# A change to a kernel

A Trainium2 kernel in Tile. Each change is traced through the code before it is run; then its result is given, and at the end why.

## The inputs

From the reference program:

~~~python
D_MODEL = 1024
BATCH = 1
SEQ = 256
DEPTH = 2
D_MIX = D_MODEL
LRU_WIDTH = D_MIX // 2
LRU_BLOCKS = 8
LRU_BLOCK_W = LRU_WIDTH // LRU_BLOCKS
LRU_C = 8.0
CONV_WIDTH = 4
CONV_PAD = (CONV_WIDTH // 2, CONV_WIDTH - 1 - CONV_WIDTH // 2)
N_HEADS = 8
N_KV_HEADS = 2
KV_GROUP = N_HEADS // N_KV_HEADS
HEAD_DIM = (D_MIX - LRU_WIDTH) // N_HEADS
ATT_WIDTH = N_HEADS * HEAD_DIM
KV_WIDTH = N_KV_HEADS * HEAD_DIM
WINDOW = 128
BLOCK = 128
N_BUCKETS = 32
MAX_DISTANCE = 128
D_FF = ((8 * D_MODEL // 3 + 255) // 256) * 256
FFN_RES = 0.5
EPS = 1e-6
NEG_INF = -1e30
D_IN = 2 * LRU_WIDTH + ATT_WIDTH + 2 * KV_WIDTH
SPLITS = (LRU_WIDTH, 2 * LRU_WIDTH, 2 * LRU_WIDTH + ATT_WIDTH, 2 * LRU_WIDTH + ATT_WIDTH + KV_WIDTH)
kernel_name = 'hymba_style_rglru_swa_macaron_encoder'
~~~

The reference program's inputs, by name, type and shape:

~~~text
x: float32 [1, 256, 1024]
ffn1_norm: float32 [2, 1024]
ffn1_w_gate: float32 [2, 1024, 2816]
ffn1_w_up: float32 [2, 1024, 2816]
ffn1_w_down: float32 [2, 2816, 1024]
mix_norm: float32 [2, 1024]
w_in: float32 [2, 1024, 1792]
conv_w: float32 [2, 4, 512]
conv_b: float32 [2, 512]
lru_w_a: float32 [2, 2, 8, 64, 64]
lru_b_a: float32 [2, 2, 512]
lru_w_x: float32 [2, 2, 8, 64, 64]
lru_b_x: float32 [2, 2, 512]
lru_lambda: float32 [2, 2, 512]
attn_sink: float32 [2, 8]
rel_bias: float32 [32, 8]
lru_out_norm: float32 [2, 512]
attn_out_norm: float32 [2, 512]
w_out: float32 [2, 1024, 1024]
ffn2_norm: float32 [2, 1024]
ffn2_w_gate: float32 [2, 1024, 2816]
ffn2_w_up: float32 [2, 1024, 2816]
ffn2_w_down: float32 [2, 2816, 1024]
final_norm: float32 [1024]
~~~

## The kernel

This version passes the check below. Parts that the changes do not touch are left out, as marked.

~~~python
import math
from contextlib import ExitStack
import concourse.bass as bass
import concourse.tile as tile
from concourse import mybir
from concourse._compat import with_exitstack
F32 = mybir.dt.float32
F32R = mybir.dt.float32r
AF = mybir.ActivationFunctionType
ALU = mybir.AluOpType
PSUM = bass.MemoryType.PSUM
DRAM = bass.MemoryType.DRAM
DEPTH = 2
DM = 1024
KD = DM // 128
DFF = 2816
NM = DFF // 128
T = 256
LW = 512
NT = LW // 128
NH = 8
NKV = 2
EPS = 1e-6
# ... lines 24 to 29 stand in the diff
@with_exitstack
def encoder_kernel(
    ctx: ExitStack,
    tc: tile.TileContext,
    x: bass.AP,
    ffn1_norm: bass.AP,
    ffn1_w_gate: bass.AP,
    ffn1_w_up: bass.AP,
# ... lines 38 to 50 left out
    attn_out_norm: bass.AP,
# ... lines 52 to 60 left out
):
    nc = tc.nc
    pe, act, dve, pool = nc.tensor, nc.scalar, nc.vector, nc.gpsimd
    def P(name, bufs, **kw):
        return ctx.enter_context(tc.tile_pool(name=name, bufs=bufs, **kw))
    const = P("const", 1)
    raw_p = P("raw", RAWS)
    ring_p = P("ring", SLOTS)
    x_p = P("xhl", 1)
    res_p = P("res", 1)
    xn_p = P("xn", 1)
    gain_p = P("gain", 1)
    h_p = P("h", 8)
# ... lines 74 to 87 stand in the diff
    def add_raw(src, shape):
        raws.append((src, shape))
        return len(raws) - 1
    def add_half(name, pieces, form):
        index[name] = len(halves)
        halves.append((name, pieces, form))
    def cols(w, c):
        return add_raw(w[:, c:c + 256].rearrange("(k p) c -> p k c", p=128), "kc")
# ... lines 96 to 101 left out
    def plan_ffn(st, wg, wu, wd):
        def down(p):
            r = rows(wd, p * 256)
            for j in range(2):
                add_half((st, "d", 2 * p + j), [(r, j)], "rc")
        for p in range(NM // 2):
            rg = cols(wg, p * 256)
            ru = cols(wu, p * 256)
            if p == 0:
                for j in range(2):
                    head_half((st, "g", j), rg, j)
                    head_half((st, "u", j), ru, j)
            else:
                for j in range(2):
                    col_half((st, "g", 2 * p + j), rg, j)
                for j in range(2):
                    col_half((st, "u", 2 * p + j), ru, j)
                down(p - 1)
        down(NM // 2 - 1)
    def plan_mix(st, wi, wo):
        def two(name, c, i):
            r = cols(wi, c)
            for j in range(2):
                col_half((st, name, i + j), r, j)
        r = cols(wi, 1536)
        for j in range(2):
            head_half((st, "kv", j), r, j)
        two("xr", 0, 0)
        two("xr", 256, 2)
        two("gt", 512, 0)
        two("gt", 768, 2)
        ra = cols(wi, 1024)
        rb = cols(wi, 1280)
        for i in range(4):
            add_half((st, "q", i), [(ra, i * 64, 0, 64), (rb, i * 64, 64, 64)], "kc")
        for p in range(4):
            r = rows(wo, p * 256)
            for j in range(2):
                add_half((st, "o", 2 * p + j), [(r, j)], "rc")
# ... lines 141 to 145 left out
    for j, (_, pieces, _) in enumerate(halves):
        for pc in pieces:
            last_use[pc[0]] = j
    raw_t = {}
    slot_t = {}
    used = set()
    state = {"raw": 0, "half": 0, "freed": 0}
    def load_raw():
        r = state["raw"]
# ... lines 155 to 157 left out
        t = raw_p.tile([128, 2048], F32, tag="raw", name="raw")
        if shape == "kc":
            v = t.rearrange("p (k c) -> p k c", k=KD)
# ... lines 161 to 163 left out
        if r < 2:
            if r == 1:
                for j in range(2):
                    for q in range(2):
                        vv, ss = raw_t[q]
                        nc.sync.dma_start(out=vv[:, 4 * j:4 * j + 4, :], in_=ss[:, 4 * j:4 * j + 4, :])
# ... lines 170 to 173 left out
        state["raw"] = r + 1
    def prep_one():
        j = state["half"]
        name, pieces, form = halves[j]
        for pc in pieces:
            while state["raw"] <= pc[0]:
                load_raw()
        wh = ring_p.tile([128, 1024], F32R, tag="wh", name="wh")
        wl = ring_p.tile([128, 1024], F32R, tag="wl", name="wl")
        for pc in pieces:
            v = raw_t[pc[0]][0]
            if form == "kc":
                _, c, d, n = pc
                src = v[:, :, c:c + n]
                h3 = wh.rearrange("p (k c) -> p k c", k=KD)[:, :, d:d + n]
                l3 = wl.rearrange("p (k c) -> p k c", k=KD)[:, :, d:d + n]
            elif form == "kh":
                src = v[:, 4 * pc[1]:4 * pc[1] + 4, :]
                h3, l3 = (w.rearrange("p (k c) -> p k c", k=4) for w in (wh, wl))
            else:
                src = v[:, pc[1], :]
                h3, l3 = wh, wl
            act.activation(out=h3, in_=src, func=AF.Copy)
            dve.tensor_sub(out=l3, in0=src, in1=h3.bitcast(F32))
        slot_t[name] = (wh, wl)
        state["half"] = j + 1
        for pc in pieces:
# ... lines 201 to 213 stand in the diff
    eye_t = const.tile([128, 128], F32, name="eye_t")
    half_t = const.tile([128, 1], F32, name="half_t")
    ones_t = const.tile([128, 1], F32, name="ones_t")
    xt = [res_p.tile([128, DM], F32, name=f"x{t}", tag=f"x{t}") for t in range(2)]
    par = const.tile([128, NT, N_ROWS], F32, name="par")
    hba = const.tile([128, NT, 4], F32, name="hba")
    hbx = const.tile([128, NT, 4], F32, name="hbx")
    s_pos = const.tile([128, NT, 4], F32, name="s_pos")
    s_neg = const.tile([128, NT, 4], F32, name="s_neg")
    bias_t = const.tile([128, NH, 384], F32, name="bias_t")
    sink_t = const.tile([128, DEPTH, NH], F32, name="sink_t")
    gw = const.tile([128, 2, 2, NT, 128], F32, name="gw")
    xr_t = const.tile([128, NT, T + 4], F32, name="xr_t")
    gains = []
    for l in range(DEPTH):
        gains += [ffn1_norm[l], mix_norm[l], ffn2_norm[l]]
    gains.append(final_norm)
    gain_t = {}
# ... lines 232 to 238 stand in the diff
            for d in range(2):
                for e in range(2):
                    pool.dma_start(
                        out=gw[64 * e:64 * e + 64, a, d, :, 64 * e:64 * e + 64],
                        in_=w[l, d].rearrange("(t e) c o -> e c t o", e=2)[e],
                    )
    def two_k(name):
        return a_p.tile([128, 512], F32, tag="a", name=name)
    def load_x(t):
        for hf in range(2):
            sl = slice(hf * 512, hf * 512 + 512)
# ... lines 250 to 255 stand in the diff
        nc.scalar.dma_start(out=eye_t, in_=eye)
        gain_t[0] = g
    def setup_params():
        rows_t = two_k("rows_t")[:N_ROWS, :]
        srcs = [(R_CONVW, conv_w.rearrange("l j c -> (l j) c")), (R_CONVB, conv_b),
                (R_BA, lru_b_a.rearrange("l d c -> (l d) c")), (R_BX, lru_b_x.rearrange("l d c -> (l d) c")),
                (R_LAM, lru_lambda.rearrange("l d c -> (l d) c")), (R_GREC, lru_out_norm)]
        for r, s in srcs:
            pool.dma_start(out=rows_t[r:r + s.shape[0], :], in_=s)
        pool.dma_start(out=sink_t, in_=attn_sink.partition_broadcast(128))
        rb = mix_p.tile([33, NH], F32, tag="rb", name="rb")
        oh = two_k("oh")[:33, :]
# ... lines 268 to 285 stand in the diff
        ld = dram.tile([NH, 512], F32, name="ld")
        lb = dram.tile([NH, 128, 512], F32, name="lb")
        pool.dma_start(out=ld[:, :], in_=line)
        pool.dma_start(out=lb[:, :, :], in_=ld[:, :].rearrange("h (o c) -> h o c", o=1).to_broadcast([NH, 128, 512]))
        base = lb[:, :, :]
        pool.dma_start(out=bias_t, in_=bass.AP(base.tensor, base.offset + 127, [[511, 128], [128 * 512, NH], [1, 384]]))
        dve.tensor_scalar(hba, par[:, :, R_BA:R_BA + 4], 0.5, None, ALU.mult)
        dve.tensor_scalar(hbx, par[:, :, R_BX:R_BX + 4], 0.5, None, ALU.mult)
        lam = par[:, :, R_LAM:R_LAM + 4]
        t = {n: mix_p.tile([128, NT, 4], F32, tag="sp_" + n, name="sp_" + n) for n in ("p", "n", "w", "w2", "y")}
        dve.tensor_scalar(t["n"], lam, -1.0, 0.0, ALU.mult, ALU.max)
        dve.tensor_scalar(t["y"], lam, 0.0, None, ALU.max)
        dve.tensor_tensor(out=t["y"], in0=t["y"], in1=t["n"], op=ALU.add)
        act.activation(out=t["y"], in_=t["y"], func=AF.Exp, scale=-1.0 / 16)
        for _ in range(4):
            dve.tensor_tensor(out=t["y"], in0=t["y"], in1=t["y"], op=ALU.mult)
        dve.tensor_scalar(t["w"], t["y"], 2.0, None, ALU.add)
        dve.reciprocal(out=t["w"], in_=t["w"])
        dve.tensor_tensor(out=t["w"], in0=t["w"], in1=t["y"], op=ALU.mult)
        dve.tensor_tensor(out=t["w2"], in0=t["w"], in1=t["w"], op=ALU.mult)
        dve.tensor_scalar(t["p"], t["w2"], 1.0 / 17, None, ALU.mult)
        for k in range(7, 0, -1):
            dve.scalar_tensor_tensor(out=t["p"], in0=t["p"], scalar=1.0 / (2 * k + 1), in1=t["w2"], op0=ALU.add, op1=ALU.mult)
        dve.scalar_tensor_tensor(out=t["p"], in0=t["p"], scalar=1.0, in1=t["w"], op0=ALU.add, op1=ALU.mult)
        dve.scalar_tensor_tensor(out=t["p"], in0=t["p"], scalar=2.0, in1=t["n"], op0=ALU.mult, op1=ALU.add)
        dve.tensor_scalar(s_pos, t["p"], 4.0, None, ALU.mult)
        dve.tensor_scalar(s_neg, t["p"], -4.0, None, ALU.mult)
    xn_t = {}
    late_setup = []
    cur = {}
    def rstd_of(ss, n):
        st = st_p.tile([128, 2], F32, tag="rstd", name="rstd")
        if n == 2:
            dve.tensor_scalar(st[:, 0:1], ss[:, 0:1], ss[:, 1:2], EPS, ALU.add, ALU.add)
        else:
# ... lines 321 to 334 stand in the diff
            dve.scalar_tensor_tensor(out=xn[:, sl], in0=xt[t][:, sl], scalar=r, in1=gain_t[gi][:, sl],
# ... lines 336 to 342 stand in the diff
    def split_T(src, t, pname, dst):
        ps = bank(pname)
        for j in range(4):
            pe.transpose(ps[:, j * 128:(j + 1) * 128], src[:, j * 128:(j + 1) * 128], eye_t)
        for src, xh, xl in dst(ps):
            act.activation(out=xh, in_=src, func=AF.Copy)
            dve.tensor_sub(out=xl, in0=src, in1=xh.bitcast(F32))
    def transposes(t):
        if t == 0:
            new_x()
        xn = xn_t.pop(t)
        ts_ = slice(t * 128, (t + 1) * 128)
        parts = []
        for hf in range(2):
            ps = bank("ab"[t])
            for j in range(4):
                k = hf * 4 + j
                pe.transpose(ps[:, j * 128:(j + 1) * 128], xn[:, k * 128:(k + 1) * 128], eye_t)
                if j % 2:
                    p3 = ps[:, (j - 1) * 128:(j + 1) * 128].rearrange("p (k c) -> p k c", k=2)
                    parts.append((p3, cur["h"][:, k - 1:k + 1, ts_], cur["l"][:, k - 1:k + 1, ts_]))
        for p3, xh, xl in parts:
            act.activation(out=xh, in_=p3, func=AF.Copy)
        for p3, xh, xl in parts:
            dve.tensor_sub(out=xl, in0=p3, in1=xh.bitcast(F32))
    def natural(outs, ws, t):
        ts_ = slice(t * 128, (t + 1) * 128)
        xh, xl = cur["h"], cur["l"]
        for p in range(2):
            for k in range(KD):
                for dst, w in zip(outs, ws):
                    wh, wl = w[k // 4]
                    c = slice((k % 4) * 256, (k % 4) * 256 + 256)
                    if p == 0:
                        pe.matmul(dst, xh[:, k, ts_], wh[:, c], start=(k == 0), stop=False)
                        pe.matmul(dst, xh[:, k, ts_], wl[:, c], start=False, stop=False)
                    else:
                        pe.matmul(dst, xl[:, k, ts_], wh[:, c], start=False, stop=(k == KD - 1))
    def proj(dst, w, t0, t1):
        wh, wl = w
        xh, xl = cur["h"], cur["l"]
        for k in range(KD):
            ks = slice(k * 128, (k + 1) * 128)
            pe.matmul(dst, wh[:, ks], xh[:, k, t0:t1], start=(k == 0), stop=False)
            pe.matmul(dst, wh[:, ks], xl[:, k, t0:t1], start=False, stop=False)
            pe.matmul(dst, wl[:, ks], xh[:, k, t0:t1], start=False, stop=(k == KD - 1))
    def stream(acc, ah, al, w, t, hfs, first, last):
        wh, wl = w
        ts_ = slice(t * 128, (t + 1) * 128)
        for hf in hfs:
            cs = slice(hf * 512, hf * 512 + 512)
# ... lines 394 to 434 stand in the diff
                    pe.transpose(ps[:, c:c + 128], hn_t[t][:, m * 128:(m + 1) * 128], eye_t)
            for m in range(2):
                split_h(m, ps[:, m * T:(m + 1) * T])
        def gated(g, u):
            th = ep_p.tile([128, T], F32, tag="th", name="th")
            hf = ep_p.tile([128, T], F32, tag="hf", name="hf")
            act.activation(out=th, in_=g, func=AF.Tanh, scale=0.5)
            dve.scalar_tensor_tensor(out=hf, in0=th, scalar=1.0, in1=g, op0=ALU.add, op1=ALU.mult)
            dve.tensor_tensor(out=hf, in0=hf, in1=u, op=ALU.mult)
            return hf
        def split_h(m, src):
            hh = h_p.tile([128, T], F32R, tag="hh", name="hh")
            hl = h_p.tile([128, T], F32R, tag="hl", name="hl")
            act.activation(out=hh, in_=src, func=AF.Copy)
            dve.tensor_sub(out=hl, in0=src, in1=hh.bitcast(F32))
# ... lines 450 to 459 stand in the diff
            ps = gu_ps.pop(m)
            split_h(m, gated(ps[:, 0:T], ps[:, T:2 * T]))
        def dn(m, t, hfs, fin):
# ... lines 463 to 469 stand in the diff
        def tail(t, part):
            ms = range(NM - TAIL, NM)
# ... lines 472 to 491 stand in the diff
                gu(m, 0, T, True)
                epilogue(m)
                if m == HEAD:
                    head_end()
                if st == (0, 0):
                    if m == 4:
                        late_setup.append(setup_params())
                    if m == 9:
                        setup_params2(*late_setup.pop())
                while nd <= m - LAG and nd < NM - TAIL and m > HEAD:
# ... lines 502 to 508 stand in the diff
        ps_x = {}
        xc_t, ge_t, a_t, yh_t, yl_t = {}, {}, {}, {}, {}
        q_t = mix_p.tile([128, NT, T], F32, tag="q", name="q_t")
        k_t = mix_p.tile([128, T], F32, tag="k", name="k_t")
        kv_t = mix_p.tile([128, 2, 256], F32, tag="kv", name="kv_t")
        w_t = [w_p.tile([128, 4, T], F32, tag="w", name="w_t") for _ in range(2)]
# ... lines 515 to 548 stand in the diff
            o = xc_t[c] = h_p.tile([128, T], F32R, tag="hh", name="xc").bitcast(F32)
# ... lines 550 to 580 stand in the diff
            act.activation(out=g, in_=ps, func=AF.Copy)
            act.activation(out=x2, in_=ps, func=AF.Square)
            dve.tensor_scalar(x2, x2, 0.044715, 1.0, ALU.mult, ALU.add)
            dve.tensor_tensor(out=x2, in0=x2, in1=g, op=ALU.mult)
            act.activation(out=x2, in_=x2, func=AF.Tanh, scale=math.sqrt(2.0 / math.pi))
            dve.scalar_tensor_tensor(out=g, in0=x2, scalar=1.0, in1=g, op0=ALU.add, op1=ALU.mult)
        def y_rec(c):
            g = ge_t[c]
            hs = i_t[:, 2 * c, :]
            dve.tensor_tensor(out=hs, in0=hs, in1=i_t[:, 2 * c + 1, :], op=ALU.add)
            dve.scalar_tensor_tensor(out=hs, in0=hs, scalar=0.5, in1=g, op0=ALU.mult, op1=ALU.mult)
            gr = par[:, c, R_GREC + l:R_GREC + l + 1]
            yh = yh_t[c] = h_p.tile([128, T], F32R, tag="hh", name="yh")
            yl_t[c] = h_p.tile([128, T], F32R, tag="hl", name="yl")
# ... lines 595 to 601 stand in the diff
            for b in range(2):
                for e in range(2):
                    es = slice(64 * e, 64 * e + 64)
                    pe.matmul(banks[e][:, b * T:(b + 1) * T], q_t[es, i, b * 128:(b + 1) * 128], k_t[es, :],
                              start=True, stop=True)
# ... lines 607 to 613 stand in the diff
                    dve.tensor_tensor_reduce(
                        pr[e][:, b, :], banks[e][:, b * T:(b + 1) * T], bias_t[:, h, 128 * (1 - b):128 * (1 - b) + T],
                        1.0, sink_t[:, l, h:h + 1], ALU.add, ALU.max, mx[:, 2 * e + b:2 * e + b + 1])
                dve.tensor_scalar(nm[:, 2 * e:2 * e + 2], mx[:, 2 * e:2 * e + 2], -1.0, None, ALU.mult)
                for b in range(2):
                    act.activation(out=pr[e][:, b, :], in_=pr[e][:, b, :], func=AF.Exp,
                                   bias=nm[:, 2 * e + b:2 * e + b + 1], accum_out=sm[:, e, b:b + 1])
            stat[i] = (pr, nm, sm)
        den_t = mix_p.tile([128, 2, NH], F32, tag="den", name="den_t")
        po = {}
        def att_pt(i):
            pr = stat[i][0]
            for e in range(2):
                ps = bank("b")
                for kb in range(2):
                    for b in range(2):
                        c = kb * T + b * 128
                        pe.transpose(ps[:, c:c + 128], pr[e][:, b, kb * 128:(kb + 1) * 128], eye_t)
                pt = late["pt"][:, e, :]
                act.activation(out=pt, in_=ps, func=AF.Copy)
        def att_pv(i):
            _, nm, sm = stat.pop(i)
            if not po:
                for b in range(2):
                    po[b] = bank("a")
            for e in range(2):
                h = i + 4 * e
                pt = late["pt"][:, e, :]
                for b in range(2):
                    for kb in range(2):
                        c = kb * T + b * 128
                        pe.matmul(po[b][:, h * 64:(h + 1) * 64], pt[:, c:c + 128], kv_t[:, kb, 128 + e * 64:128 + (e + 1) * 64],
                                  start=(kb == 0), stop=(kb == 1))
                se = st_p.tile([128, 2], F32, tag="se", name="se")
                act.activation(out=se, in_=nm[:, 2 * e:2 * e + 2], func=AF.Exp, bias=sink_t[:, l, h:h + 1])
                dve.tensor_tensor(out=den_t[:, :, h], in0=se, in1=sm[:, e, :], op=ALU.add)
# ... lines 650 to 656 stand in the diff
            ss = st_p.tile([128, 2], F32, tag="ss", name="ss")
            act.activation(out=late["pt"][:, t, :], in_=o, func=AF.Square, scale=1.0 / math.sqrt(LW), accum_out=ss[:, 0:1])
            r = rstd_of(ss, 1)
            dve.scalar_tensor_tensor(out=o, in0=o, scalar=r, in1=ga_t, op0=ALU.mult, op1=ALU.mult)
# ... lines 661 to 670 stand in the diff
            for hf in range(2):
                sl = slice(hf * 512, hf * 512 + 512)
                dve.scalar_tensor_tensor(out=xt[t][:, sl], in0=acc_r[t][hf], scalar=rr[t], in1=xt[t][:, sl],
                                         op0=ALU.mult, op1=ALU.add)
# ... lines 675 to 790 stand in the diff
            n = s + 1
            if n == 3 * DEPTH:
                boundary(tail, evac, n, None, last=True)
                break
            stages.append(mix(n // 3) if n % 3 == 1 else ffn((n // 3, n % 3), None))
            boundary(tail, evac, n, stages[n][0])
_INS = ['x', 'ffn1_norm', 'ffn1_w_gate', 'ffn1_w_up', 'ffn1_w_down', 'mix_norm', 'w_in', 'conv_w', 'conv_b',
        'lru_w_a', 'lru_b_a', 'lru_w_x', 'lru_b_x', 'lru_lambda', 'attn_sink', 'rel_bias', 'lru_out_norm',
        'attn_out_norm', 'w_out', 'ffn2_norm', 'ffn2_w_gate', 'ffn2_w_up', 'ffn2_w_down', 'final_norm']
_OUTS = [((1, 256, 1024), 'float32')]
def _constants():
# ... lines 802 to 806 left out
    large = 8 + (np.log(nf / np.float32(8)) / np.float32(math.log(16)) * np.float32(8)).astype(np.int32)
# ... lines 808 to 814 left out
def kernel(**inputs):
# ... lines 816 to 823 left out
    for name in _INS + list(consts):
        a = _np.ascontiguousarray(consts[name] if name in consts else inputs[name])
        arrays[f"in_{name}_dram"] = a
        args.append(nc.dram_tensor(f"in_{name}_dram", a.shape, _mybir.dt.from_np(a.dtype), kind="ExternalInput").ap())
    for i, (shape, dtype) in enumerate(_OUTS):
        dt = _mybir.dt.from_np(_np.dtype(dtype))
        args.append(nc.dram_tensor(f"out_{i}_dram", shape, dt, kind="ExternalOutput").ap())
# ... lines 831 to 834 left out
~~~

## The check

Each version is built for the chip and then run in the instruction-level simulator with its race detector on. The run must end, and the outputs must be finite and agree with the reference within bounds. A version can fail by a data race, a semaphore race, a deadlock, NaN or inf, wrong values, a read of memory that it has not written, or a refusal by the build. The simulator fills memory that was never written with NaN and refuses most reads of bytes that still belong to an earlier tile. Tile gives a tile its slot at its first write; tiles of one tag take their slots in the order in which the code first writes them, while other ready work may be reordered; a deadlock over slots is found when the kernel is built.

## Change 1, to the kernel above

~~~diff
--- before.py
+++ after.py
@@ -24,6 +24,8 @@
 SLOTS = 8
 RAWS = 3
 LAG = 2
+AHEAD = 5
+FRONT = 400
 TAIL = 4
 HEAD = 2
 R_CONVW, R_CONVB, R_BA, R_BX, R_LAM, R_GREC, N_ROWS = 0, 8, 10, 14, 18, 22, 24
@@ -74,14 +76,20 @@
     ep_p = P("ep", 2)
     st_p = P("st", 3)
     mix_p = P("mix", 1)
+    pr_p = P("pr", 2)
     a_p = P("a", 4)
     w_p = P("w", 2)
     ps_a = P("ps_a", 2, space=PSUM)
     ps_b = P("ps_b", 2, space=PSUM)
-    ps_g = P("ps_g", 4, space=PSUM)
+    ps_g = P("ps_g", 2, space=PSUM)
+    ps_c = P("ps_c", 2, space=PSUM)
     dram = P("dram", 1, space=DRAM)
     def bank(pool_):
-        return {"a": ps_a, "b": ps_b, "g": ps_g}[pool_].tile([128, 512], F32, tag=pool_, name="ps_" + pool_)
+        if pool_ == "gc":
+            turn.append(turn.pop(0))
+            pool_ = turn[0]
+        return {"a": ps_a, "b": ps_b, "g": ps_g, "c": ps_c}[pool_].tile([128, 512], F32, tag=pool_, name="ps_" + pool_)
+    turn = ["c", "g"]
     halves = []
     index = {}
     raws = []
@@ -201,13 +209,15 @@
             if last_use[pc[0]] == j:
                 del raw_t[pc[0]]
                 load_raw()
-    def pump(limit=99):
-        while limit > 0 and state["half"] < len(halves):
+    def prefetch(target):
+        while state["half"] <= min(target, len(halves) - 1):
             j = state["half"]
             if j >= SLOTS and halves[j - SLOTS][0] not in used:
                 return
             prep_one()
-            limit -= 1
+    def W(*name):
+        prefetch(index[name] + AHEAD)
+        return slot_t[name]
     def done(name):
         used.add(name)
         del slot_t[name]
@@ -232,7 +242,7 @@
     def load_gain(i):
         if i < len(gains):
             g = gain_p.tile([128, DM], F32, tag="g", name="g")
-            pool.dma_start(out=g, in_=gains[i].partition_broadcast(128))
+            nc.sync.dma_start(out=g, in_=gains[i].partition_broadcast(128))
             gain_t[i] = g
     def load_gates(l):
         for a, w in ((0, lru_w_a), (1, lru_w_x)):
@@ -250,6 +260,9 @@
             nc.sync.dma_start(out=xt[t][:, sl], in_=x[0, t * 128:(t + 1) * 128, sl])
     def setup_early():
         dve.memset(half_t, -0.5)
+        dve.memset(ones_t, 1.0)
+        dve.memset(gw, 0.0)
+        dve.memset(xr_t, 0.0)
         load_x(0)
         g = gain_p.tile([128, DM], F32, tag="g", name="g")
         nc.scalar.dma_start(out=g, in_=gains[0].partition_broadcast(128))
@@ -268,18 +281,14 @@
         pool.memset(rb[32:33, :], -1e30)
         pool.dma_start(out=rb[0:32, :], in_=rel_bias)
         pool.dma_start(out=oh, in_=onehot)
-        pool.memset(ones_t, 1.0)
-        pool.memset(gw, 0.0)
-        pool.memset(xr_t, 0.0)
         load_gates(0)
-        load_gain(1)
         return rows_t, rb, oh
     def setup_params2(rows_t, rb, oh):
-        ps = bank("g")
+        ps = bank("gc")
         for c in range(NT):
             pe.transpose(ps[:, c * N_ROWS:(c + 1) * N_ROWS], rows_t[:, c * 128:(c + 1) * 128], eye_t[:N_ROWS, :N_ROWS])
         act.activation(out=par.rearrange("p a b -> p (a b)"), in_=ps[:, :NT * N_ROWS], func=AF.Copy)
-        ps = bank("g")
+        ps = bank("gc")
         pe.matmul(ps[:NH, :], rb, oh, start=True, stop=True)
         line = two_k("line")[:NH, :]
         act.activation(out=line, in_=ps[:NH, :], func=AF.Copy)
@@ -321,14 +330,17 @@
             dve.tensor_scalar(st[:, 0:1], ss[:, 0:1], EPS, None, ALU.add)
         pool.tensor_tensor(out=st[:, 1:2], in0=st[:, 0:1], in1=half_t, op=ALU.pow)
         return st[:, 1:2]
+    ss_t = {}
+    def squares(t, hf):
+        if hf == 0:
+            ss_t[t] = st_p.tile([128, 2], F32, tag="ss", name="ss")
+            xn_t[t] = xn_p.tile([128, DM], F32, tag="xn", name="xn")
+        sl = slice(hf * 512, hf * 512 + 512)
+        act.activation(out=xn_t[t][:, sl], in_=xt[t][:, sl], func=AF.Square,
+                       scale=1.0 / math.sqrt(DM), accum_out=ss_t[t][:, hf:hf + 1])
     def norm(t, gi, dst=None):
-        ss = st_p.tile([128, 2], F32, tag="ss", name="ss")
-        xn = xn_p.tile([128, DM], F32, tag="xn", name="xn")
-        for hf in range(2):
-            sl = slice(hf * 512, hf * 512 + 512)
-            act.activation(out=xn[:, sl], in_=xt[t][:, sl], func=AF.Square,
-                           scale=1.0 / math.sqrt(DM), accum_out=ss[:, hf:hf + 1])
-        r = rstd_of(ss, 2)
+        r = rstd_of(ss_t[t], 2)
+        xn = xn_t[t]
         w = 512 if dst is not None else 256
         for c in range(0, DM, w):
             sl = slice(c, c + w)
@@ -336,7 +348,6 @@
                                      op0=ALU.mult, op1=ALU.mult)
             if dst is not None:
                 nc.sync.dma_start(out=dst[:, sl], in_=xn[:, sl])
-        xn_t[t] = xn
     def new_x():
         cur["h"] = x_p.tile([128, KD, T], F32R, tag="xh", name="xh")
         cur["l"] = x_p.tile([128, KD, T], F32R, tag="xl", name="xl")
@@ -394,41 +405,48 @@
             pe.matmul(acc[hf], ah[:, ts_], wh[:, cs], start=first, stop=False)
             pe.matmul(acc[hf], ah[:, ts_], wl[:, cs], start=False, stop=False)
             pe.matmul(acc[hf], al[:, ts_], wh[:, cs], start=False, stop=last)
+    def front():
+        return tc.high_priority(offset=FRONT)
     def boundary(tail, evac, gi, head, last=False):
-        load_gain(gi)
         tail(0, 0)
-        evac(0)
-        norm(0, gi, out[0, 0:128, :] if last else None)
+        with front():
+            for hf in range(2):
+                evac(0, hf)
+                squares(0, hf)
+            norm(0, gi, out[0, 0:128, :] if last else None)
+        tail(1, 1)
+        with front():
+            evac(1, 0)
+            if not last:
+                transposes(0)
+            squares(1, 0)
+        tail(1, 2)
+        with front():
+            evac(1, 1)
+            squares(1, 1)
+            norm(1, gi, out[0, 128:256, :] if last else None)
         if last:
-            tail(1, 0)
-            evac(1)
-            norm(1, gi, out[0, 128:256, :])
             return
-        tail(1, 1)
-        transposes(0)
-        pump(2)
-        tail(1, 2)
-        evac(1)
-        norm(1, gi)
         head(0)
-        transposes(1)
+        with front():
+            transposes(1)
         head(1)
-        pump()
+        load_gain(gi + 1)
     def ffn(st, acc_done):
         gu_ps = {}
         hh_t = {}
         acc = {}
         hn_t = {}
         def head(t):
-            ps = [bank("g")[:, 0:256] for _ in range(2)]
-            natural(ps, [[slot_t[st, n, j] for j in range(2)] for n in "gu"], t)
+            ps = [bank("gc")[:, 0:256] for _ in range(2)]
+            natural(ps, [[W(st, n, j) for j in range(2)] for n in "gu"], t)
             hn_t[t] = gated(*ps)
             if t == 1:
                 for n in "gu":
                     for j in range(2):
                         done((st, n, j))
         def head_end():
-            ps = bank("g")
+            ps = bank("gc")
             for t in range(2):
                 for m in range(2):
                     c = m * T + t * 128
@@ -450,10 +468,10 @@
             hh_t[m] = (hh, hl)
         def gu(m, t0, t1, fin):
             if m not in gu_ps:
-                gu_ps[m] = bank("g")
+                gu_ps[m] = bank("gc")
             ps = gu_ps[m]
             for nm, c in (("g", 0), ("u", T)):
-                proj(ps[:, c + t0:c + t1], slot_t[st, nm, m], t0, t1)
+                proj(ps[:, c + t0:c + t1], W(st, nm, m), t0, t1)
                 if fin:
                     done((st, nm, m))
         def epilogue(m):
@@ -463,7 +481,7 @@
             if t not in acc:
                 acc[t] = [bank("ab"[t]) for _ in range(2)]
             hh, hl = hh_t[m]
-            stream(acc[t], hh, hl, slot_t[st, "d", m], t, hfs, m == 0, m == NM - 1)
+            stream(acc[t], hh, hl, W(st, "d", m), t, hfs, m == 0, m == NM - 1)
             if fin:
                 done((st, "d", m))
                 del hh_t[m]
@@ -472,20 +490,13 @@
             if part in (0, 1):
                 for m in ms:
                     dn(m, t, (0,), False)
-            if part == 0:
+            if part in (0, 2):
                 for m in ms:
                     dn(m, t, (1,), t == 1)
-            elif part == 1:
-                for m in ms[:2]:
-                    dn(m, t, (1,), t == 1)
-            else:
-                for m in ms[2:]:
-                    dn(m, t, (1,), t == 1)
-        def evac(t):
-            for hf in range(2):
-                sl = slice(hf * 512, hf * 512 + 512)
-                dve.scalar_tensor_tensor(out=xt[t][:, sl], in0=acc[t][hf], scalar=0.25, in1=xt[t][:, sl],
-                                         op0=ALU.mult, op1=ALU.add)
+        def evac(t, hf):
+            sl = slice(hf * 512, hf * 512 + 512)
+            dve.scalar_tensor_tensor(out=xt[t][:, sl], in0=acc[t][hf], scalar=0.25, in1=xt[t][:, sl],
+                                     op0=ALU.mult, op1=ALU.add)
         def body():
             nd = 0
             for m in range(HEAD, NM):
@@ -502,7 +513,6 @@
                     dn(nd, 0, (0, 1), False)
                     dn(nd, 1, (0, 1), True)
                     nd += 1
-                pump()
         return head, body, tail, evac
     def mix(l):
         st = (l, 1)
@@ -515,34 +525,28 @@
         i_t = mix_p.tile([128, 2 * NT, T], F32, tag="i", name="i_t")
         late = {}
         ga_t = mix_p.tile([128, LW], F32, tag="ga", name="ga_t")
-        def two(name, i, t0, t1, fin, tmp):
-            if i // 2 not in tmp:
-                tmp[i // 2] = bank("g")
-            c = (i % 2) * T
-            proj(tmp[i // 2][:, c + t0:c + t1], slot_t[st, name, i], t0, t1)
-            if fin:
-                done((st, name, i))
+        def unit(name, i):
+            ps = bank("gc")[:, 0:T]
+            proj(ps, W(st, name, i), 0, T)
+            done((st, name, i))
+            return ps
         def head(t):
             if t == 0:
-                ps_x["kv"] = bank("g")
+                ps_x["kv"] = bank("gc")
             ps = ps_x["kv"]
-            natural([ps[:, t * 256:t * 256 + 256]], [[slot_t[st, "kv", j] for j in range(2)]], t)
+            natural([ps[:, t * 256:t * 256 + 256]], [[W(st, "kv", j) for j in range(2)]], t)
             if t == 1:
                 for j in range(2):
                     done((st, "kv", j))
                 act.activation(out=kv_t.rearrange("p t c -> p (t c)"), in_=ps, func=AF.Copy)
         def head_end():
-            ps = bank("g")
+            ps = bank("gc")
             for t in range(2):
                 pe.transpose(ps[:, t * 128:(t + 1) * 128], kv_t[:, t, 0:128], eye_t)
             act.activation(out=k_t, in_=ps[:, 0:T], func=AF.Copy)
-        def xr_pair(i):
-            two("xr", i, 0, T, True, ps_x)
-            two("xr", i + 1, 0, T, True, ps_x)
-            act.activation(out=xr_t[:, i:i + 2, 2:2 + T],
-                           in_=ps_x[i // 2].rearrange("p (i c) -> p i c", i=2), func=AF.Copy)
+        def xr(i):
+            act.activation(out=xr_t[:, i, 2:2 + T], in_=unit("xr", i), func=AF.Copy)
             conv(i)
-            conv(i + 1)
         def conv(c):
             w = lambda j: par[:, c, R_CONVW + 4 * l + j:R_CONVW + 4 * l + j + 1]
             b = par[:, c, R_CONVB + l:R_CONVB + l + 1]
@@ -550,31 +554,35 @@
             dve.tensor_scalar(o, xr_t[:, c, 0:T], w(0), b, ALU.mult, ALU.add)
             for j in range(1, 4):
                 dve.scalar_tensor_tensor(out=o, in0=xr_t[:, c, j:j + T], scalar=w(j), in1=o, op0=ALU.mult, op1=ALU.add)
-        def lru_gate(c, d):
-            ps = bank("g")
-            for a in range(2):
-                pe.matmul(ps[:, a * T:(a + 1) * T], gw[:, a, d, c, :], xc_t[c], start=True, stop=True)
-            n = c * 2 + d
-            pc = 2 * l + d
-            if d == 0:
-                a_t[c] = two_k("a_t").rearrange("p (d c) -> p d c", d=2)
-            w, i, a = w_t[n // 4][:, n % 4, :], i_t[:, n, :], a_t[c][:, d, :]
-            act.activation(out=w, in_=ps[:, 0:T], func=AF.Tanh, scale=0.5, bias=hba[:, c, pc:pc + 1])
-            act.activation(out=i, in_=ps[:, T:2 * T], func=AF.Tanh, scale=0.5, bias=hbx[:, c, pc:pc + 1])
-            act.activation(out=a, in_=w, func=AF.Exp, scale=s_neg[:, c, pc:pc + 1], bias=s_neg[:, c, pc:pc + 1])
-            act.activation(out=w, in_=w, func=AF.Tanh, scale=s_pos[:, c, pc:pc + 1], bias=s_pos[:, c, pc:pc + 1])
-            a2 = ep_p.tile([128, T], F32, tag="hf", name="a2")
-            act.activation(out=a2, in_=a, func=AF.Square)
-            dve.scalar_tensor_tensor(out=w, in0=a2, scalar=1.0, in1=w, op0=ALU.add, op1=ALU.mult)
-            dve.scalar_tensor_tensor(out=i, in0=i, scalar=1.0, in1=xc_t[c], op0=ALU.add, op1=ALU.mult)
-        def lru_scan(c, d):
-            n = c * 2 + d
-            w, i, a = w_t[n // 4][:, n % 4, :], i_t[:, n, :], a_t[c][:, d, :]
-            dve.scalar_tensor_tensor(out=i, in0=i, scalar=0.5, in1=w, op0=ALU.mult, op1=ALU.mult)
-            if d == 0:
-                dve.tensor_tensor_scan(i, a, i, 0.0, ALU.mult, ALU.add)
-            else:
-                dve.tensor_tensor_scan(i[:, ::-1], a[:, ::-1], i[:, ::-1], 0.0, ALU.mult, ALU.add)
+        def lru_gate(c):
+            a_t[c] = a_p.tile([128, 2, T], F32, tag="a", name="a_t")
+            w2, i2 = w_t[c // 2][:, 2 * (c % 2):2 * (c % 2) + 2, :], i_t[:, 2 * c:2 * c + 2, :]
+            if "a2" not in late:
+                late["a2"] = xn_p.tile([128, DM], F32, tag="xn", name="a2").rearrange("p (e d c) -> p e d c", e=2, d=2)
+            a2 = late["a2"][:, c % 2]
+            pss = [bank("gc") for _ in range(2)]
+            for d in range(2):
+                for a in range(2):
+                    pe.matmul(pss[d][:, a * T:(a + 1) * T], gw[:, a, d, c, :], xc_t[c], start=True, stop=True)
+            for d in range(2):
+                pc = 2 * l + d
+                ps, w, i, a = pss[d], w2[:, d, :], i2[:, d, :], a_t[c][:, d, :]
+                act.activation(out=w, in_=ps[:, 0:T], func=AF.Tanh, scale=0.5, bias=hba[:, c, pc:pc + 1])
+                act.activation(out=i, in_=ps[:, T:2 * T], func=AF.Tanh, scale=0.5, bias=hbx[:, c, pc:pc + 1])
+                act.activation(out=a, in_=w, func=AF.Exp, scale=s_neg[:, c, pc:pc + 1], bias=s_neg[:, c, pc:pc + 1])
+                act.activation(out=w, in_=w, func=AF.Tanh, scale=s_pos[:, c, pc:pc + 1], bias=s_pos[:, c, pc:pc + 1])
+            act.activation(out=a2, in_=a_t[c], func=AF.Square)
+            dve.scalar_tensor_tensor(out=w2, in0=a2, scalar=1.0, in1=w2, op0=ALU.add, op1=ALU.mult)
+            dve.scalar_tensor_tensor(out=i2, in0=i2, scalar=1.0,
+                                     in1=xc_t[c].rearrange("p (o c) -> p o c", o=1).to_broadcast([128, 2, T]),
+                                     op0=ALU.add, op1=ALU.mult)
+        def lru_scan(c):
+            w2, i2 = w_t[c // 2][:, 2 * (c % 2):2 * (c % 2) + 2, :], i_t[:, 2 * c:2 * c + 2, :]
+            dve.scalar_tensor_tensor(out=i2, in0=i2, scalar=0.5, in1=w2, op0=ALU.mult, op1=ALU.mult)
+            a, i = a_t[c][:, 0, :], i2[:, 0, :]
+            dve.tensor_tensor_scan(i, a, i, 0.0, ALU.mult, ALU.add)
+            a, i = a_t[c][:, 1, :], i2[:, 1, :]
+            dve.tensor_tensor_scan(i[:, ::-1], a[:, ::-1], i[:, ::-1], 0.0, ALU.mult, ALU.add)
         def gelu(c, ps):
             x2 = ep_p.tile([128, T], F32, tag="th", name="x2")
             g = ge_t[c] = h_p.tile([128, T], F32R, tag="hl", name="ge").bitcast(F32)
@@ -595,7 +603,13 @@
             act.activation(out=yh, in_=hs, func=AF.Copy, scale=gr)
             dve.scalar_tensor_tensor(out=yl_t[c], in0=hs, scalar=gr, in1=yh.bitcast(F32),
                                      op0=ALU.mult, op1=ALU.subtract)
-            act.activation(out=late["sq"][:, c, :], in_=hs, func=AF.Square, scale=1.0 / math.sqrt(LW))
+            if c % 2:
+                sq = late["sq"]
+                hp = i_t.rearrange("p (c d) t -> p c d t", d=2)[:, c - 1:c + 1, 0, :]
+                act.activation(out=sq[:, c - 1:c + 1, :], in_=hp, func=AF.Square, scale=1.0 / math.sqrt(LW))
+            if c == 3:
+                dve.tensor_tensor(out=sq[:, 0:2, :], in0=sq[:, 0:2, :], in1=sq[:, 2:4, :], op=ALU.add)
+                dve.tensor_tensor(out=sq[:, 0, :], in0=sq[:, 0, :], in1=sq[:, 1, :], op=ALU.add)
         stat = {}
         def att_logits(i):
             banks = [bank("g") for _ in range(2)]
@@ -607,7 +621,7 @@
             mx = st_p.tile([128, 4], F32, tag="mx", name="mx")
             nm = st_p.tile([128, 4], F32, tag="nm", name="nm")
             sm = st_p.tile([128, 2, 2], F32, tag="sm", name="sm")
-            pr = [two_k("pr").rearrange("p (b c) -> p b c", b=2) for _ in range(2)]
+            pr = [pr_p.tile([128, 2, T], F32, tag=f"pr{e}", name="pr") for e in range(2)]
             for e in range(2):
                 h = i + 4 * e
                 for b in range(2):
@@ -650,7 +664,7 @@
         def att_norm(t):
             rc = st_p.tile([128, NH, 1], F32, tag="rc", name="rc")
             dve.reciprocal(out=rc[:, :, 0], in_=den_t[:, t, :])
-            o = two_k("o")
+            o = late["o"][:, t, :]
             dve.tensor_tensor(out=o.rearrange("p (h d) -> p h d", h=NH),
                               in0=po[t].rearrange("p (h d) -> p h d", h=NH),
                               in1=rc.to_broadcast([128, NH, 64]), op=ALU.mult)
@@ -661,10 +675,11 @@
             return o
         acc_r, acc_a = {}, {}
         rr = {}
-        def rec(t):
-            acc_r[t] = [bank("g") for _ in range(2)]
-            for k in range(4):
-                stream(acc_r[t], yh_t[k], yl_t[k], slot_t[st, "o", k], t, (0, 1), k == 0, k == 3)
+        def rec(t, ks):
+            if t not in acc_r:
+                acc_r[t] = [bank("cg"[t]) for _ in range(2)]
+            for k in ks:
+                stream(acc_r[t], yh_t[k], yl_t[k], W(st, "o", k), t, (0, 1), k == 0, k == 3)
                 if t == 1:
                     done((st, "o", k))
         def rec_evac(t):
@@ -675,116 +690,100 @@
         def rec_stats():
             for t in range(2):
                 ps = bank("b")
-                for c in range(NT):
-                    pe.matmul(ps[:, 0:1], late["sq"][:, c, t * 128:(t + 1) * 128], ones_t, start=(c == 0), stop=(c == NT - 1))
+                pe.matmul(ps[:, 0:1], late["sq"][:, 0, t * 128:(t + 1) * 128], ones_t, start=True, stop=True)
                 rr[t] = rstd_of(ps, 1)
         def att_mm(k, t, hfs, fin):
             if t not in acc_a:
                 acc_a[t] = [bank("ab"[t]) for _ in range(2)]
-            stream(acc_a[t], yh_t[4 + k], yl_t[4 + k], slot_t[st, "o", 4 + k], t, hfs, k == 0, k == 3)
+            stream(acc_a[t], yh_t[4 + k], yl_t[4 + k], W(st, "o", 4 + k), t, hfs, k == 0, k == 3)
             if fin:
                 done((st, "o", 4 + k))
         def tail(t, part):
             if part in (0, 1):
                 for k in range(4):
                     att_mm(k, t, (0,), False)
-            if part == 0:
+            if part in (0, 2):
                 for k in range(4):
                     att_mm(k, t, (1,), t == 1)
-            elif part == 1:
-                for k in range(2):
-                    att_mm(k, t, (1,), t == 1)
-            else:
-                for k in range(2, 4):
-                    att_mm(k, t, (1,), t == 1)
-        def evac(t):
-            for hf in range(2):
-                sl = slice(hf * 512, hf * 512 + 512)
-                dve.tensor_tensor(out=xt[t][:, sl], in0=acc_a[t][hf], in1=xt[t][:, sl], op=ALU.add)
+        def evac(t, hf):
+            sl = slice(hf * 512, hf * 512 + 512)
+            dve.tensor_tensor(out=xt[t][:, sl], in0=acc_a[t][hf], in1=xt[t][:, sl], op=ALU.add)
         def body():
-            pool.dma_start(out=ga_t, in_=attn_out_norm[l].partition_broadcast(128))
-            g_ps, q_ps = {}, {}
+            nc.sync.dma_start(out=ga_t, in_=attn_out_norm[l].partition_broadcast(128))
             def gate(i):
-                two("gt", i, 0, T, True, g_ps)
-                if i % 2:
-                    for j in (i - 1, i):
-                        gelu(j, g_ps[i // 2][:, (j % 2) * T:(j % 2 + 1) * T])
-                pump()
+                gelu(i, unit("gt", i))
             def q(i):
-                two("q", i, 0, T, True, q_ps)
-                if i % 2:
-                    act.activation(out=q_t[:, i - 1:i + 1, :], in_=q_ps[i // 2].rearrange("p (i c) -> p i c", i=2),
-                                   func=AF.Copy, scale=0.125)
-                pump()
-            def lru(c):
-                for d in range(2):
-                    lru_gate(c, d)
-            xr_pair(0)
+                act.activation(out=q_t[:, i, :], in_=unit("q", i), func=AF.Copy, scale=0.125)
+            xr(0)
             head_end()
-            pump()
-            xr_pair(2)
-            pump()
+            for i in range(1, 4):
+                xr(i)
             gate(0)
+            lru_gate(0)
             gate(1)
-            lru(0)
+            lru_gate(1)
+            q(0)
             gate(2)
-            lru(1)
+            lru_gate(2)
+            q(1)
             gate(3)
-            lru(2)
-            q(0)
-            lru(3)
-            q(1)
+            lru_gate(3)
             for w in w_t:
                 act.activation(out=w, in_=w, func=AF.Sqrt)
             if l == 0:
                 load_gates(1)
-            for c in range(2):
-                for d in range(2):
-                    lru_scan(c, d)
+            q(2)
             att_logits(0)
-            q(2)
             q(3)
-            for c in range(2, 4):
-                for d in range(2):
-                    lru_scan(c, d)
-            att_logits(1)
-            late["sq"] = w_p.tile([128, 4, T], F32, tag="w", name="sq")
-            late["pt"] = w_p.tile([128, 4, T], F32, tag="w", name="pt").rearrange("p (e a) c -> p e (a c)", e=2)
+            for c in range(NT):
+                lru_scan(c)
+            t_h = x_p.tile([128, KD, T], F32R, tag="xh", name="t_h").bitcast(F32)
+            t_l = x_p.tile([128, KD, T], F32R, tag="xl", name="t_l").bitcast(F32)
+            late["sq"] = t_h[:, 0:4, :]
+            late["pt"] = t_h[:, 4:8, :].rearrange("p (e a) c -> p e (a c)", e=2)
+            late["o"] = t_l[:, 0:4, :].rearrange("p (e a) c -> p e (a c)", e=2)
             for i in range(4):
                 att_pt(i)
-                if i < 2:
-                    att_logits(i + 2)
+                if i < 3:
+                    att_logits(i + 1)
                 y_rec(i)
+                rec(0, [i])
                 att_pv(i)
             rec_stats()
-            rec(0)
+            rec_evac(0)
+            rec(1, range(2))
             o0 = att_norm(0)
-            rec_evac(0)
-            rec(1)
             o1 = att_norm(1)
-            rec_evac(1)
             for k in range(4, 8):
                 yh_t[k] = h_p.tile([128, T], F32R, tag="hh", name="yh")
                 yl_t[k] = h_p.tile([128, T], F32R, tag="hl", name="yl")
-            for t, o in ((0, o0), (1, o1)):
+            def o_split(t, o):
                 ts_ = slice(t * 128, (t + 1) * 128)
                 split_T(o, t, "b", lambda ps: [
                     (ps[:, j * 128:(j + 1) * 128], yh_t[4 + j][:, ts_], yl_t[4 + j][:, ts_]) for j in range(4)])
-            pump()
+            o_split(0, o0)
+            rec(1, range(2, 4))
+            o_split(1, o1)
+            rec_evac(1)
         return head, body, tail, evac
     with tc.manual_schedule(engines={mybir.EngineType.PE, mybir.EngineType.SP, mybir.EngineType.Pool}):
         setup_early()
         for _ in range(RAWS):
             load_raw()
         stages = [ffn((0, 0), None)]
-        norm(0, 0)
-        transposes(0)
-        norm(1, 0)
-        pump(4)
+        with front():
+            for hf in range(2):
+                squares(0, hf)
+            norm(0, 0)
+            transposes(0)
+            for hf in range(2):
+                squares(1, hf)
+            norm(1, 0)
         stages[0][0](0)
-        transposes(1)
+        with front():
+            transposes(1)
         stages[0][0](1)
-        pump()
+        load_gain(1)
         for s in range(3 * DEPTH):
             _, body, tail, evac = stages[s]
             body()
~~~

### Trace

1. Hunks in order.
- `AHEAD = 5`, `FRONT = 400` added.
- Pools: `pr_p` (2 bufs); `ps_g` 4 becomes `ps_g` 2 plus `ps_c` 2; `bank("gc")` alternates g, c.
- `pump` becomes `prefetch`/`W`; ring tags wh/wl, 8 slots.
- `load_gain` moves to the sync queue; tag g, 1 buf.
- Memsets of `ones_t`, `gw`, `xr_t` move to DVE in `setup_early`; `load_gain(1)` leaves `setup_params`.
- `setup_params2` uses "gc".
- `squares` is split from `norm`; tags ss, xn (1 buf).
- `boundary` is reordered, with `high_priority`; gain load goes to the end.
- ffn: "gc" banks, `W`, per-half `evac`, new tail parts.
- mix: `unit`, `xr`, paired `lru_gate`/`lru_scan`, `a2` on tag xn.
- `y_rec` squares in pairs; `pr` in `pr_p`; `o`, `sq`, `pt` on tags xh/xl.
- `rec` on banks c/g, `rec_stats` with one matmul, body reordered, prologue.

2. PSUM total: 2+2+2+2 = 8 banks, as before. SBUF grows by `pr0`, `pr1`: 2 tags × 2 bufs × 2·256·4 B = 8 KiB. A rough sum in KiB: const 24.5 (bias 12, gw 8, xr 4.1), raw 24, ring 64, xhl 16, res 8, xn 4, gain 4, h 16, ep 4, mix 17 plus small tiles, a 8, w 8, pr 8, which gives about 206. That is near the 208 usable, so bytes follow.
- const: 512+32+32+384+4·64+12288+64+8192+4160 = 25920.
- Large pools: 24576+65536+16384+8192+4096+4096+16384+4096+8192+8192+8192 = 167936.
- mix: 4096+1024+2048+8192+2048+64+32+320 = 17824.
- st: 7 tags × 3 × 32 = 672.
- Total 212352 against about 208 KiB, so only about 500 B spare. It fits if padding is 32 B per partition and the figure of about 208 KiB in the Trainium skill, SBUF — State Buffer, is exact. Tiles in left-out lines are not counted. A refusal stays possible.

3. Does `W` always find its name in `slot_t`? Half j is prepared only once half j−8 is in `used`. Stage (0,0) order: g0 u0 g1 u1 (0–3), g2 g3 u2 u3 (4–7), d0 d1 (8, 9), g4 g5 u4 u5 (10–13), d2 d3 (14, 15), g6 g7 u6 u7 (16–19), d4 d5 (20, 21).
- head: W(g0) prepares 0–5; W(g1), index 2, prepares to 7. head(1) marks 0–3 done.
- m=2: g2 (4) prepares to 9; u2 (6) prepares 10 and 11. No dn, since `m > HEAD` fails.
- m=3: g3 done, u3 (7) prepares 12 (4 used). dn 0 (8) prepares 13; dn 1 (9) prepares 14.
- m=4: g4 (10) prepares 15; u4 (12) prepares 16, 17 (8, 9 used). dn 2 (14) finds its half and prepares 18; 19 needs 11 and waits.
- m=5: g5 done; u5 (13) targets 18, already prepared; dn 3 (15) prepares 19, 20.
- m=6: g6 (16) prepares 21; u6 (18) prepares 22, 23. dn 4 is 20, present.
The pattern then repeats with period 6.

4. Last trips. g20 g21 u20 u21 are 58–61, d18 d19 62–63, d20 d21 64–65; d16, d17 are 56, 57. `nd < 18` stops at d17. At m=21 all up to 61 are used. tail(0,0): d18 (62) prepares to 67, d20 (64) to 69; d21 targets 70, which needs 62 and returns. tail(1,2) has `fin` true and frees 62–65. The next head needs 66–69 or 66–67, all present.

5. Mix order, relative: kv 0–1, xr 2–5, gt 6–9, q 10–13, o 14–21. Use follows index order except q0 (10) before gt2 (8): it needs index 2 used, which holds. q3 (13) prepares to 18. `rec(0,[i])` marks nothing done; o3 (17) targets 22, prepares 21 (13 used) and stops at 22. `rec(1, …)` frees 14–17. The tail's o4..o7 then prepare 23–25 (with 22), and W(o7)=21 targets 26, blocked until tail(1,2). The ffn head needs 22–25: present. Each new slot's previous tenant has its matmuls earlier on PE, so no ring cycle forms.

6. Tag xn, one buffer. tail(1,1) is followed by `evac(1,0)`, `transposes(0)`, `squares(1,0)`. The new xn is first written after the PE transposes of the old one, which sit after tail(1,1) on PE. On ACT the copies of `transposes(0)` do not need the new xn. In the last boundary, `xn_t[0]` is read only by the output DMA, which `norm(0)` issues before. `a2` is written after `transposes(1)`; halves `c % 2` are each written before being read. Its last reader is in `lru_gate(3)`, well before the next `squares(0,0)`.

7. Gain, one buffer. `load_gain(gi+1)` on the ordered SP queue waits for `norm(1, gi)`, which depends only on tails whose raw loads precede it in SP order. `gains` has 7 entries; boundary n=5 loads gain 6, and the last boundary returns first. Every `gain_t[gi]` exists before its norm.

8. Tags xh/xl. `t_h` and `t_l` are created after `q(3)`, the last reader of `cur`. First write of `t_h` is the pt copy in `att_pt(0)`. Is anything read unwritten? `pt` is `[128, 2, 512]` over rows 4:8, each e written whole. `sq` rows 0:2 are written at c=1 and 2:4 at c=3, from `i_t` rows 2c, which hold `hs`. The sums give `sq[:,0,:]` over all four chunks, and `rec_stats` follows. `o[:, t, :]` is 512 wide, written whole in `att_norm(t)`. Engines write float32 views of float32r tiles, as `conv` does; no float32r matmul consumes these views. `new_x` in the next boundary comes after `o_split(1)`.

9. Bank g conflict? `att_logits` takes both g banks. `acc_r[0]` is on `"cg"[0]` = c, first written at i=0 and held to `rec_evac(0)`. Does any "gc" bank come between? None after `q(3)`, so c is undisturbed. `acc_r[1]` takes g after `att_logits(3)`, issued at i=2, whose readers are DVE reduces needing `pr` slots. `pr0`/`pr1` have 2 bufs: logits(i+1) follows `att_pt(i)`, so at most two are alive. `po` holds both a banks until `att_norm`; `acc_a[0]` comes later. The b banks rotate with prompt readers.

10. "gc" rotation in mix. `ps_x["kv"]` is copied in head(1). `unit` banks are read immediately; `lru_gate` takes one g and one c. `q(3)` after `att_logits(0)` may wait on a g bank whose reduce needs `k_t`, `q_t[:,0]`, `bias_t`, all earlier. In ffn, head takes two banks and frees them through `gated`. Each accumulation group in a shared bank ends before the next `start=True`.

11. Tags hh/hl, 8 bufs: xc 4 + yh 4, ge 4 + yl 4. `yh_t[4..7]` reuse the xc slots. `yl_t[4..7]` reuse the ge slots, released at `y_rec`. `o_split(0)` before `rec(1, range(2,4))` therefore needs no slot of yh 2, 3. Tag a: `a_t` 4 of 4, freed by `lru_scan`.

12. Values. Tail parts: 0 covers both halves for t=0; parts 1 and 2 cover halves 0 and 1 for t=1. `evac(1,0)` reads a bank finished in part 1. `norm` overwrites squares after `rstd`. The broadcast `in1` is `[128,2,T]` with step 0, starting at partition 0 like `i2`. The Sqrt follows all four `lru_gate` calls. `rec_evac(0)` needs `rr[0]`, set just before. The memsets precede `load_gates(0)`. The bodies of `tc.high_priority` are builder behaviour on which the Trainium skill does not say anything.

13. Weighing. No certain fault appeared. The possible ones, in order met: SBUF refusal with only about 500 B spare (step 2), then a slot cycle from reordering under `front()`. The riskiest new access is `sq`/`pt`/`o` on tags xh/xl, closed by their creation after `q(3)` and by the c=1 and c=3 writes before `rec_stats()`. The forecast is a pass.

Verdict before the run: it passes the check (chance of passing: 66 in 100).

### Result

The version passed the check.

## Why change 1 passed

A near version deadlocked:

~~~text
DeadlockException: Deadlock detected!
Tile ps_g_2792 (needed by I-2794, InstMatmult from kernel.py::625) is waiting for a slot of tag 'g' of pool 'ps_g' (bufs=2); all of that tag's slots are held by ps_g_2760, ps_g_2791.
Tile t_h_2853 (needed by I-2963, InstActivation from kernel.py::615) is waiting for a slot of tag 'xh' of pool 'xhl' (bufs=1); all of that tag's slots are held by xh_2186.
Tile wh_3027 (needed by I-3029, InstActivation from kernel.py::204) is waiting for a slot of tag 'wh' (without tag= or offset=, a tile's tag is its name) of pool 'ring' (bufs=8); all of that tag's slots are held by wh_2576, wh_2586, wh_2590, wh_2663, wh_2761, wh_2812, wh_2896, wh_2964.
[cut]
~~~

From that version to this one (the hunks that bear on the fault; one other is left out):

~~~diff
--- before.py
+++ after.py
@@ -526,11 +526,9 @@
         late = {}
         ga_t = mix_p.tile([128, LW], F32, tag="ga", name="ga_t")
-        def two(name, i, t0, t1, fin, tmp):
-            if i // 2 not in tmp:
-                tmp[i // 2] = bank("gc")
-            c = (i % 2) * T
-            proj(tmp[i // 2][:, c + t0:c + t1], W(st, name, i), t0, t1)
-            if fin:
-                done((st, name, i))
+        def unit(name, i):
+            ps = bank("gc")[:, 0:T]
+            proj(ps, W(st, name, i), 0, T)
+            done((st, name, i))
+            return ps
         def head(t):
             if t == 0:
@@ -717,18 +711,12 @@
         def body():
             nc.sync.dma_start(out=ga_t, in_=attn_out_norm[l].partition_broadcast(128))
-            g_ps, q_ps = {}, {}
             def gate(i):
-                two("gt", i, 0, T, True, g_ps)
-                if i % 2:
-                    for j in (i - 1, i):
-                        gelu(j, g_ps[i // 2][:, (j % 2) * T:(j % 2 + 1) * T])
+                gelu(i, unit("gt", i))
             def q(i):
-                two("q", i, 0, T, True, q_ps)
-                if i % 2:
-                    act.activation(out=q_t[:, i - 1:i + 1, :], in_=q_ps[i // 2].rearrange("p (i c) -> p i c", i=2),
-                                   func=AF.Copy, scale=0.125)
-            xr_pair(0)
+                act.activation(out=q_t[:, i, :], in_=unit("q", i), func=AF.Copy, scale=0.125)
+            xr(0)
             head_end()
-            xr_pair(2)
+            for i in range(1, 4):
+                xr(i)
             gate(0)
             lru_gate(0)
~~~

The weak place is `q(2)`, `att_logits(0)`, `q(3)` now that `ps_g` has 2 bufs. `att_logits` takes both slots: `banks = [bank("g") for _ in range(2)]`. The deciding rule comes from the code and the message: a tile waits for a free slot of its tag, and PE runs in written order under `tc.manual_schedule`.

In the near version `two` opened `tmp[i // 2] = bank("gc")` at `q(2)`, and the copy ran only under `if i % 2`, in `q(3)`. In layer 0 that is "gc" call 43 (27 in the first ffn, then the 16th in mix), and odd calls fall on g. The second logits bank needed that slot, whose release needed the matmuls of `q(3)`, queued behind it.

By the hunk offsets, line 625 of the near version is the matmul in `att_logits`, so `ps_g_2792` is the second logits bank and `ps_g_2791` the first. By the count above, the other holder, `ps_g_2760`, is the q pair bank. The waits of `t_h_2853` and `wh_3027` likely follow from the same stalled `q(3)`.

The original kernel had `two` as well, protected by 4 bufs and by `q(2)`, `q(3)` being adjacent.

Here `unit` takes one bank per projection, and `act.activation(out=q_t[:, i, :], in_=unit("q", i), ...)` reads it at once, so nothing is held across `att_logits(0)`. `q(3)` is call 49, on g, and waits on reduces whose inputs come earlier. Behaviour on the chip: not run.

The trace in hindsight. Step 10 decided it: "`unit` banks are read immediately". Step 13 ranked `sq`/`pt`/`o` as riskiest, though the near run points to bank g around `att_logits(0)`.

Step 5 has three false statements:
- "index order except q0 (10) before gt2 (8)": q1 (11) also precedes gt3 (9); it needs index 3 used, which holds.
- "o3 (17) targets 22, prepares 21": o2 (16) prepares 21.
- "The tail's o4..o7 then prepare 23–25 (with 22)": 22 is prepared before the tail, by `W(st, "o", 3)` in `rec(1, range(2, 4))`, once 14 is used.

Step 2's 212352 recounts correctly, but it rested on guessed padding and left-out lines, and its rough "const 24.5" is low: 25920 B is 25.3 KiB. Step 12 left `tc.high_priority` open. The result settles both for this check: the build found space, and no slot cycle arose under `front()`.

To carry over. When a PSUM tag loses bufs or a call is moved between the two halves of a shared bank, list the banks still open at each call that takes every slot of the tag. Check that each one's last matmul comes before that call in PE order, and that its reader needs nothing queued behind the call.
